# Expert weight-unit loads shared between the SP and GpSimd DMA queues, in both MoE layers

A Trainium2 kernel in raw Bass, reviewed for correctness before it was run.

## The reference

~~~python
import jax
import jax.numpy as jnp
from jax import lax
import numpy as np
D_MODEL = 1024
BATCH = 1
SEQ = 256
DEPTH = 2
CHUNK = 64
Q_BLOCK = 128
N_A_LAYERS = DEPTH // 2
N_B_LAYERS = DEPTH - N_A_LAYERS
CONV_WIDTH = 31
N_HEADS = 8
QK_NOPE_DIM = 128
QK_ROPE_DIM = 64
QK_DIM = QK_NOPE_DIM + QK_ROPE_DIM
V_HEAD_DIM = 128
KV_LORA_RANK = D_MODEL // 4
Q_LORA_RANK = 3 * KV_LORA_RANK // 2
ROPE_THETA = 10000.0
SOFTMAX_SCALE = QK_DIM ** -0.5
N_GROUPS = 4
EXPERTS_PER_GROUP = 8
N_EXPERTS = N_GROUPS * EXPERTS_PER_GROUP
TOP_K_IN_GROUP = 2
D_EXPERT = D_MODEL // 2
EPS = 1e-6
MASK_VALUE = -1e30
kernel_name = "conv_mla_yoco_hier_moe_block"
def rms_norm(x, g):
    xf = x.astype(jnp.float32)
    y = xf * lax.rsqrt(jnp.mean(xf * xf, axis=-1, keepdims=True) + EPS)
    return (y * g.astype(jnp.float32)).astype(x.dtype)
def layer_norm(x, g, b):
    xf = x.astype(jnp.float32)
    mu = jnp.mean(xf, axis=-1, keepdims=True)
    var = jnp.mean(jnp.square(xf - mu), axis=-1, keepdims=True)
    y = (xf - mu) * lax.rsqrt(var + EPS)
    return (y * g.astype(jnp.float32) + b.astype(jnp.float32)).astype(x.dtype)
def rope_tables(positions):
    inv_freq = ROPE_THETA ** (-jnp.arange(0, QK_ROPE_DIM, 2, dtype=jnp.float32) / QK_ROPE_DIM)
    ang = positions.astype(jnp.float32)[..., None] * inv_freq
    return jnp.cos(ang)[:, :, None, :], jnp.sin(ang)[:, :, None, :]
def rope_tail(x, cos, sin):
    x_nope = x[..., :QK_NOPE_DIM]
    xr = x[..., QK_NOPE_DIM:].astype(jnp.float32)
    x1, x2 = jnp.split(xr, 2, axis=-1)
    rot = jnp.concatenate([x1 * cos - x2 * sin, x1 * sin + x2 * cos], axis=-1)
    return jnp.concatenate([x_nope, rot.astype(x.dtype)], axis=-1)
def conformer_conv_module(h, norm_g, pw1_w, pw1_b, dw_w, dw_b, ln_g, ln_b, pw2_w, pw2_b):
    hn = rms_norm(h, norm_g)
    a, gate = jnp.split(hn @ pw1_w + pw1_b, 2, axis=-1)
    u = a * jax.nn.sigmoid(gate)
    u = lax.conv_general_dilated(
        u, dw_w[:, None, :].astype(u.dtype), window_strides=(1,),
        padding=[(CONV_WIDTH - 1, 0)],
        dimension_numbers=('NWC', 'WIO', 'NWC'),
        feature_group_count=D_MODEL) + dw_b
    u = jax.nn.silu(layer_norm(u, ln_g, ln_b))
    return u @ pw2_w + pw2_b
def shared_mla_kv(h, kv_norm_g, w_dkv, kv_latent_g, w_kr, w_ukv, k_norm_g, cos, sin):
    B, S, _ = h.shape
    hn = rms_norm(h, kv_norm_g)
    c_kv = rms_norm(hn @ w_dkv, kv_latent_g)
    kv = (c_kv @ w_ukv).reshape(B, S, N_HEADS, QK_NOPE_DIM + V_HEAD_DIM)
    k_nope, v = kv[..., :QK_NOPE_DIM], kv[..., QK_NOPE_DIM:]
    k_rope = hn @ w_kr
    k = jnp.concatenate(
        [k_nope, jnp.broadcast_to(k_rope[:, :, None, :], (B, S, N_HEADS, QK_ROPE_DIM))], axis=-1)
    k = rope_tail(rms_norm(k, k_norm_g), cos, sin)
    return k, v
def chunk_causal_attention(q, k, v):
    B, S, H, Dqk = q.shape
    n_blk = S // Q_BLOCK
    qb = q.reshape(B, n_blk, Q_BLOCK, H, Dqk).transpose(1, 0, 3, 2, 4)
    key_chunk = jnp.arange(S) // CHUNK
    def one_block(args):
        q_blk, blk = args
        q_chunk = (blk * Q_BLOCK + jnp.arange(Q_BLOCK)) // CHUNK
        allowed = key_chunk[None, :] <= q_chunk[:, None]
        s = jnp.einsum('bhqd,bkhd->bhqk', q_blk, k).astype(jnp.float32) * SOFTMAX_SCALE
        s = jnp.where(allowed, s, MASK_VALUE)
        p = jax.nn.softmax(s, axis=-1).astype(v.dtype)
        return jnp.einsum('bhqk,bkhd->bqhd', p, v)
    out = lax.map(one_block, (qb, jnp.arange(n_blk)))
    return out.transpose(1, 0, 2, 3, 4).reshape(B, S, H, v.shape[-1])
def mla_attention_layer(h, k, v, norm_g, w_dq, q_latent_g, w_uq, q_norm_g, w_o, cos, sin):
    B, S, _ = h.shape
    hn = rms_norm(h, norm_g)
    c_q = rms_norm(hn @ w_dq, q_latent_g)
    q = (c_q @ w_uq).reshape(B, S, N_HEADS, QK_DIM)
    q = rope_tail(rms_norm(q, q_norm_g), cos, sin)
    o = chunk_causal_attention(q, k, v)
    return o.reshape(B, S, N_HEADS * V_HEAD_DIM) @ w_o
def hierarchical_moe(h, norm_g, w_group, b_group, w_router, b_router, w_gate_up, w_down):
    B, S, D = h.shape
    xt = rms_norm(h, norm_g).reshape(B * S, D)
    g_prob = jax.nn.softmax((xt @ w_group + b_group).astype(jnp.float32), axis=-1)
    g_idx = jnp.argmax(g_prob, axis=-1)
    g_w = jnp.take_along_axis(g_prob, g_idx[:, None], axis=-1)
    e_logits = (xt @ w_router + b_router).astype(jnp.float32).reshape(-1, N_GROUPS, EXPERTS_PER_GROUP)
    e_logits = jnp.take_along_axis(e_logits, g_idx[:, None, None], axis=1)[:, 0]
    e_prob = jax.nn.softmax(e_logits, axis=-1)
    top_p, top_i = lax.top_k(e_prob, TOP_K_IN_GROUP)
    top_p = top_p / jnp.sum(top_p, axis=-1, keepdims=True)
    expert_id = g_idx[:, None] * EXPERTS_PER_GROUP + top_i
    gates = jnp.sum(jax.nn.one_hot(expert_id, N_EXPERTS, dtype=jnp.float32)
                    * (g_w * top_p)[..., None], axis=1).astype(xt.dtype)
    def expert_step(acc, ex):
        w_gu, w_d, g = ex
        a, b = jnp.split(xt @ w_gu, 2, axis=-1)
        return acc + ((jax.nn.silu(a) * b) @ w_d) * g[:, None], None
    y, _ = lax.scan(expert_step, jnp.zeros_like(xt), (w_gate_up, w_down, gates.T))
    return y.reshape(B, S, D)
def setup_inputs(seed: int = 0) -> dict:
    key = jax.random.key(seed)
    ks = iter(jax.random.split(key, 40))
    def nrm(shape, scale):
        return jax.random.normal(next(ks), shape, jnp.float32) * scale
    def gain(shape):
        return 1.0 + nrm(shape, 0.05)
    D, NA, NB, L = D_MODEL, N_A_LAYERS, N_B_LAYERS, DEPTH
    x = nrm((BATCH, SEQ, D), 1.0)
    offsets = jax.random.randint(next(ks), (BATCH, 1), 0, 64) * CHUNK
    positions = (jnp.arange(SEQ, dtype=jnp.int32)[None, :] + offsets).astype(jnp.int32)
    return {
        "x": x,
        "positions": positions,
        "a_norm_g": gain((NA, D)),
        "a_pw1_w": nrm((NA, D, 2 * D), D ** -0.5),
        "a_pw1_b": nrm((NA, 2 * D), 0.01),
        "a_dw_w": nrm((NA, CONV_WIDTH, D), CONV_WIDTH ** -0.5),
        "a_dw_b": nrm((NA, D), 0.01),
        "a_ln_g": gain((NA, D)),
        "a_ln_b": nrm((NA, D), 0.01),
        "a_pw2_w": nrm((NA, D, D), D ** -0.5),
        "a_pw2_b": nrm((NA, D), 0.01),
        "kv_norm_g": gain((D,)),
        "w_dkv": nrm((D, KV_LORA_RANK), D ** -0.5),
        "kv_latent_g": gain((KV_LORA_RANK,)),
        "w_kr": nrm((D, QK_ROPE_DIM), D ** -0.5),
        "w_ukv": nrm((KV_LORA_RANK, N_HEADS * (QK_NOPE_DIM + V_HEAD_DIM)), KV_LORA_RANK ** -0.5),
        "k_norm_g": gain((QK_DIM,)),
        "b_norm_g": gain((NB, D)),
        "w_dq": nrm((NB, D, Q_LORA_RANK), D ** -0.5),
        "q_latent_g": gain((NB, Q_LORA_RANK)),
        "w_uq": nrm((NB, Q_LORA_RANK, N_HEADS * QK_DIM), Q_LORA_RANK ** -0.5),
        "q_norm_g": gain((NB, QK_DIM)),
        "w_o": nrm((NB, N_HEADS * V_HEAD_DIM, D), (N_HEADS * V_HEAD_DIM) ** -0.5),
        "ffn_norm_g": gain((L, D)),
        "w_group": nrm((L, D, N_GROUPS), D ** -0.5),
        "b_group": nrm((L, N_GROUPS), 0.01),
        "w_router": nrm((L, D, N_EXPERTS), D ** -0.5),
        "b_router": nrm((L, N_EXPERTS), 0.01),
        "w_gate_up": nrm((L, N_EXPERTS, D, 2 * D_EXPERT), D ** -0.5),
        "w_down": nrm((L, N_EXPERTS, D_EXPERT, D), D_EXPERT ** -0.5),
    }
def reference(x, positions, a_norm_g, a_pw1_w, a_pw1_b, a_dw_w, a_dw_b, a_ln_g, a_ln_b, a_pw2_w, a_pw2_b,
              kv_norm_g, w_dkv, kv_latent_g, w_kr, w_ukv, k_norm_g,
              b_norm_g, w_dq, q_latent_g, w_uq, q_norm_g, w_o,
              ffn_norm_g, w_group, b_group, w_router, b_router, w_gate_up, w_down):
    cos, sin = rope_tables(positions)
    h = x
    k_shared = None
    v_shared = None
    for layer in range(DEPTH):
        if layer < N_A_LAYERS:
            i = layer
            h = h + conformer_conv_module(h, a_norm_g[i], a_pw1_w[i], a_pw1_b[i], a_dw_w[i], a_dw_b[i],
                                          a_ln_g[i], a_ln_b[i], a_pw2_w[i], a_pw2_b[i])
        else:
            i = layer - N_A_LAYERS
            if i == 0:
                k_shared, v_shared = shared_mla_kv(h, kv_norm_g, w_dkv, kv_latent_g, w_kr, w_ukv,
                                                   k_norm_g, cos, sin)
            h = h + mla_attention_layer(h, k_shared, v_shared, b_norm_g[i], w_dq[i], q_latent_g[i],
                                        w_uq[i], q_norm_g[i], w_o[i], cos, sin)
        h = h + hierarchical_moe(h, ffn_norm_g[layer], w_group[layer], b_group[layer], w_router[layer],
                                 b_router[layer], w_gate_up[layer], w_down[layer])
    return h
_drawn_inputs = setup_inputs
def setup_inputs(seed=0):
    import zlib
    import numpy as np
    out = dict(_drawn_inputs(seed))
    spreads = {}
    factors = {'a_pw1_b': 4.057,
     'a_ln_b': 4.956,
     'a_pw2_b': 2.751,
     'kv_latent_g': 2.836,
     'k_norm_g': 4.324,
     'b_norm_g': 3.982,
     'q_latent_g': 3.818,
     'q_norm_g': 3.104,
     'b_group': 3.074,
     'b_router': 3.521}
    for name, (base, spread) in spreads.items():
        noise = np.random.default_rng([zlib.crc32(name.encode()), seed]).standard_normal(out[name].shape)
        drawn = base * np.exp(spread * noise) if base else spread * noise
        out[name] = jnp.asarray(drawn.astype(out[name].dtype))
    for name, factor in factors.items():
        out[name] = (out[name] * factor).astype(out[name].dtype)
    return out
~~~

## The kernel before

This version passed the check below.

Parts that the change does not touch are left out, as marked.

~~~python
from contextlib import ExitStack
import numpy as np
import concourse.bass as bass
from concourse import mybir
ALU = mybir.AluOpType
ACT = mybir.ActivationFunctionType
F32 = mybir.dt.float32
F32R = mybir.dt.float32r
I32 = mybir.dt.int32
AX_X = mybir.AxisListType.X
P = 128
EPS = 1e-6
NEG = 1e30
CAP = 32
SIDE = 4
QUAD = SIDE * CAP
ROPE_THETA = 10000.0
CHUNK = 64
GROUPS = 4
SLOTS = 10
def trunk_kernel(nc: bass.Bass, a, out):
    _, S, D = a["x"].shape
    L, NE, _, FF2 = a["w_gate_up"].shape
    F = FF2 // 2
    TT = S // P
    KD = D // P
    KF = F // P
    CW = a["a_dw_w"].shape[1]
    PAD = CW - 1
    RKV = a["w_dkv"].shape[1]
    RQ = a["w_dq"].shape[2]
    ROPE = a["w_kr"].shape[1]
    HR = ROPE // 2
    QK = a["k_norm_g"].shape[0]
    NOPE = QK - ROPE
    H = a["w_uq"].shape[2] // QK
    DV = a["w_o"].shape[1] // H
    EG = NE // GROUPS
    NR = GROUPS + NE
    PASSES = -(-S // CAP)
    QUADS = NE // SIDE
    ROUNDS = QUADS * (PASSES - 1) + 1
    HALF = 512
    assert TT == 2 and D == 2 * HALF and NOPE == P and DV == P and QUAD == P and KF * P == F and NE == 32
    with ExitStack() as ctx:
        def sb(name, shape, dt=F32):
            return ctx.enter_context(nc.sbuf_tensor(name, shape, dt))
        def sem(name):
            return ctx.enter_context(nc.semaphore(name))
        bank = [ctx.enter_context(nc.psum_tensor(f"bank{i}", [P, HALF], F32)) for i in range(8)]
        UNIT = 4 * D
# ... lines 52 to 69 left out
        NC_ = PASSES * NE + SIDE
# ... lines 71 to 160 left out
        ON_DVE, ON_POOL, ON_PE, SHARED, SPLIT = (0, 2, 3, 5), (1, 4), 6, 7, 16
        PRODUCTS = 10
        SUMS = [(ON_POOL[0], cv[:, ON_POOL[0], :], side[0], 0), (ON_POOL[1], cv[:, ON_POOL[1], :], side[1], 0), (SHARED, side[2], side[3], SPLIT)]
# ... lines 164 to 204 left out
        ):
            first = at
            for name, ap, n in parts:
                spots[name] = at
                if name.startswith("ffn_norm_p"):
                    for half in range(2):
                        loads.append((at - first + 4 * half, 4, ap[half * HALF:(half + 1) * HALF].rearrange("(p k) -> k p", k=4)))
                else:
                    loads.append((at - first, n, ap.rearrange("(k p) -> k p", p=P)))
                at += n
        N_EARLY, N_ROWS = 4 * KD, at
        GU = KD
        UNITS = KD + KF
        EARLY = UNITS * (QUADS - 1)
        slot_order = ((9, 0, 1, 2, 3, 6, 8, 4, 5, 7), (5, 4, 3, 2, 0, 1, 6, 7, 8, 9))
        turn_last = [(EARLY % SLOTS + (u - 2)) % SLOTS for u in range(UNITS)]
        turn_last[0:2] = turn_last[6:8]
        assert EARLY % SLOTS == 4 and UNITS == SLOTS + 2
        def slot_of(l, g):
            return slot_order[l][g % SLOTS]
        def slot_last(l, u):
            return slot_order[l][turn_last[u]]
        def landed_last(u, i):
            before = sum(1 for g in range(EARLY) if g % SLOTS == turn_last[u])
            again = turn_last.count(turn_last[u])
            return 16 * again * i + 16 * (before + (1 if u in (6, 7) else 0) + 1)
        def by_blocks(n):
            return n != 0
        def col(name, k=0, n=1):
# ... lines 234 to 236 left out
        def sc_junk(i, n):
            return arena[:, 9216 + i * HALF:9216 + i * HALF + n]
        def head_block(n):
            kind, t, hg = n // 4, (n % 4) // 2, n % 2
# ... lines 241 to 263 left out
        xT2_ready = sem("xT2_ready")
        pw1_done, sg_ready, u_ready, u_zero = sem("pw1_done"), sem("sg_ready"), sem("u_ready"), sem("u_zero")
        mean_set = sem("mean_set")
        tap_done, diag_ready, pe_conv_done = sem("tap_done"), sem("diag_ready"), sem("pe_conv_done")
        product_ready, pool_added, conv_dve, conv_act = sem("product_ready"), sem("pool_added"), sem("conv_dve"), sem("conv_act")
        mean_done, diff_ready = sem("mean_done"), sem("diff_ready")
        sq_ready, var_done, lstd_ready, dn_ready = sem("sq_ready"), sem("var_done"), sem("lstd_ready"), sem("dn_ready")
        c_ready, pw2_done, hb_ready = sem("c_ready"), sem("pw2_done"), sem("hb_ready")
        logits_done = sem("logits_done")
        gexp_in, gexp_ready, eexp_in, eexp_ready = sem("gexp_in"), sem("gexp_ready"), sem("eexp_in"), sem("eexp_ready")
        mask_ready, pos_done, rounds_ready = sem("mask_ready"), sem("pos_done"), sem("rounds_ready")
        count_done = sem("count_done")
        E = []
        for l in range(L):
            e = {n: sem(f"{n}_{l}") for n in (
                "gate_done", "used", "half_done", "pick_ready", "pw_ready", "g_done", "xs_ready", "silu_done", "hid_ready",
                "hT_done", "hidT_ready", "back_done", "pwT_ready", "y_ready", "s_done", "s_added")}
            e["unit_in"] = [sem(f"unit_in{i}_{l}") for i in range(SLOTS)]
            E.append(e)
        w_c, w_uq, w_ukv, w_o = sem("w_c"), sem("w_uq"), sem("w_ukv"), sem("w_o")
        ang_ready, trig = sem("ang_ready"), sem("trig")
        c_done, csq, crms_ready, cn_ready = sem("c_done"), sem("csq"), sem("crms_ready"), sem("cn_ready")
        ctr_done, cT_ready = sem("ctr_done"), sem("cT_ready")
        kvmm_done, kv_evac, qmm_done, q_evac = sem("kvmm_done"), sem("kv_evac"), sem("qmm_done"), sem("q_evac")
        kr_ready = sem("kr_ready")
        kss_ready, krms_ready, k_ready = sem("kss_ready"), sem("krms_ready"), sem("k_ready")
# ... lines 290 to 292 left out
        ptr_done, pT_dve, pT_act = sem("ptr_done"), sem("pT_dve"), sem("pT_act")
        o_done, o_dve, o_act, wo_done = sem("o_done"), sem("o_dve"), sem("o_act"), sem("wo_done")
        out_done = sem("out_done")
        block = ctx.enter_context(nc.Block())
        @block.sync
        def _(sp):
            x_t = a["x"][0].rearrange("(t p) d -> p t d", p=P)
            for t in range(TT):
                sp.dma_start(h[:, t, :], x_t[:, t, :]).then_inc(x_in[t], 16)
            pw1 = a["a_pw1_w"][0].rearrange("(k p) c -> p k c", p=P)
            def pw1_in(i):
                c0 = (i % 2) * D + (i // 2) * 2 * P
                sp.dma_start(pw1_sb[i], pw1[:, :, c0:c0 + 2 * P]).then_inc(w_pw1[i], 16)
            pw1_in(0)
            pw1_in(1)
            sp.dma_start(pw2_b_row, a["a_pw2_b"].to_broadcast([P, D])).then_inc(small_in, 16)
            sp.dma_start(inv_freq[:, :], a["inv_freq"].to_broadcast([P, HR])).then_inc(pos_in, 16)
            sp.dma_start(pos_i[:, :], a["positions"][0].rearrange("(t p) -> p t", p=P), allow_slow_non_contiguous=True).then_inc(pos_in, 16)
            for i in range(2, KD):
                pw1_in(i)
            for r, n, ap in late_rows:
                sp.dma_start(rows_b[r:r + n, :], ap, allow_slow_non_contiguous=True).then_inc(late_in, 16)
            for i in range(2):
                sp.dma_start(pw2_sb[i], a["a_pw2_w"][0].rearrange("(k p) c -> p k c", p=P)[:, :, i * HALF:(i + 1) * HALF]
                             ).then_inc(w_pw2[i], 16)
            for l in range(L):
                sp.dma_start(wr[:, l, :, 0:GROUPS], a["w_group"][l].rearrange("(k p) g -> p k g", p=P)).then_inc(small2_in, 16)
                sp.dma_start(wr[:, l, :, GROUPS:NR], a["w_router"][l].rearrange("(k p) g -> p k g", p=P)).then_inc(small2_in, 16)
                sp.dma_start(br[:, l, 0:GROUPS], a["b_group"][l:l + 1].to_broadcast([P, GROUPS])).then_inc(small2_in, 16)
                sp.dma_start(br[:, l, GROUPS:NR], a["b_router"][l:l + 1].to_broadcast([P, NE])).then_inc(small2_in, 16)
            sp.dma_start(qk_gr[:, 0, :], a["k_norm_g"][NOPE:QK].unsqueeze(0).to_broadcast([P, ROPE])).then_inc(small2_in, 16)
            sp.dma_start(qk_gr[:, 1, :], a["q_norm_g"][0:1, NOPE:QK].to_broadcast([P, ROPE])).then_inc(small2_in, 16)
            def unit_dma(l, slot, u, ex, blocks):
                src = a["w_gate_up"][l] if u < GU else a["w_down"][l]
                if blocks:
                    r0 = (u // SIDE) * HALF if u < GU else 0
                    src = src[bass.ds(ex + u % SIDE, 1), r0:r0 + HALF, :].rearrange("e (p k) c -> (e p) k c", k=4)
                else:
                    r0 = (u if u < GU else u - GU) * P
                    src = src[bass.ds(ex, SIDE), r0:r0 + P, :].rearrange("e p c -> p e c")
                sp.dma_start(unit_sb[slot], src).then_inc(E[l]["unit_in"][slot], 16)
            def unit_free(e, n, u, blocks):
                sp.wait_ge(e["used"], UNITS * n + (u // 2 * 2 + 2 if blocks else u + 1))
            def experts(l, first):
                e = E[l]
                for g in range(EARLY):
                    if g < SLOTS:
                        first(g)
                    else:
                        unit_free(e, (g - SLOTS) // UNITS, (g - SLOTS) % UNITS, by_blocks((g - SLOTS) // UNITS))
                    unit_dma(l, slot_of(l, g), g % UNITS, SIDE * (g // UNITS), by_blocks(g // UNITS))
                sp.wait_ge(rounds_ready, l + 1)
                n_last = sp.value_load(rounds_i[0:1, 0:1], min_val=1, max_val=ROUNDS)
                with sp.Fori(0, n_last) as i:
                    for u in range(UNITS):
                        if u in (6, 7):
                            unit_free(e, i + (QUADS - 1), u - 6, True)
                        else:
                            unit_free(e, i + (QUADS - 2), u + 6 if u < 2 else u, True)
                        unit_dma(l, slot_last(l, u), u, (i + (QUADS - 1)) % QUADS * SIDE, u < GU)
                return n_last
            def first_after_conv(g):
                if 1 <= g < 5:
                    sp.wait_ge(pw1_done, 2 * g)
                if g == 5:
                    sp.wait_ge(mean_done, 1)
                    sp.wait_ge(ang_ready, 1)
                if g == 7:
                    sp.wait_ge(pw2_done, 3)
                if g == 8:
                    sp.wait_ge(pw2_done, 4)
            last = experts(0, first_after_conv) + (QUADS - 2)
            unit_free(E[0], last, 6, True)
            sp.dma_start(w_dq_sb, a["w_dq"][0].rearrange("(k p) c -> p k c", p=P)).then_inc(w_c, 16)
            sp.dma_start(w_dkvr_sb[:, :, 0:RKV], a["w_dkv"].rearrange("(k p) c -> p k c", p=P)).then_inc(w_c, 16)
            sp.dma_start(w_dkvr_sb[:, :, RKV:RKV + ROPE], a["w_kr"].rearrange("(k p) c -> p k c", p=P)).then_inc(w_c, 16)
            sp.dma_start(w_uq_sb, a["w_uq"][0].rearrange("(k p) c -> p k c", p=P)).then_inc(w_uq, 16)
            unit_free(E[0], last, UNITS - 1, True)
            sp.dma_start(w_ukv_sb, a["w_ukv"].rearrange("(k p) c -> p k c", p=P)).then_inc(w_ukv, 16)
            sp.dma_start(w_o_sb, a["w_o"][0].rearrange("(k p) c -> p k c", p=P)).then_inc(w_o, 16)
            def first_after_attention(g):
                if g == 0:
                    sp.wait_ge(c_done, 4)
                if g == 1:
                    sp.wait_ge(qmm_done, 6)
                if g == 3:
                    sp.wait_ge(kvmm_done, 8)
                if g == 4:
                    sp.wait_ge(wo_done, 4)
            last = experts(1, first_after_attention) + (QUADS - 2)
            out_t = out[0].rearrange("(t p) d -> p t d", p=P)
            for j in range(4):
                tt, hf = j // 2, j % 2
                sp.wait_ge(E[1]["s_added"], 4 * last + (j + 1))
                sp.dma_start(out_t[:, tt, hf * HALF:(hf + 1) * HALF], h[:, tt, hf * HALF:(hf + 1) * HALF]).then_inc(out_done, 16)
            sp.wait_ge(out_done, 64)
        @block.gpsimd
        def _(pool):
            nc.gpsimd.memset(ident[:, :], 0.0).then_inc(zeroed, 1)
            nc.gpsimd.memset(upto[:, :], 1.0).then_inc(zeroed, 1)
            nc.gpsimd.memset(mask[:, :], 0.0).then_inc(zeroed, 1)
            pool.wait_ge(zeroed, 3)
            nc.gpsimd.affine_select(out=ident[:, :], in_=ident[:, :], compare_op=ALU.not_equal, fill=1.0, base=0,
                                    pattern=[[-1, P]], channel_multiplier=1).then_inc(const_ready, 1)
            nc.gpsimd.affine_select(out=upto[:, :], in_=upto[:, :], compare_op=ALU.is_ge, fill=0.0, base=0,
                                    pattern=[[1, P]], channel_multiplier=-1).then_inc(const_ready, 1)
            nc.gpsimd.memset(mask[0:CHUNK, S - CHUNK:S], -NEG).then_inc(const_ready, 1)
            nc.gpsimd.memset(ones[:, :], 1.0).then_inc(const_ready, 1)
            nc.gpsimd.memset(eps_c[:, :], EPS).then_inc(const_ready, 1)
            nc.gpsimd.memset(slot[:, :, :], -1.0).then_inc(const_ready, 1)
            nc.gpsimd.iota(iota_i[:, :], pattern=[[1, CAP]], base=0, channel_multiplier=0).then_inc(const_ready, 1)
            nc.gpsimd.memset(u_sb[:, :, 0:PAD], 0.0).then_inc(u_zero, 1)
            pool.wait_ge(small_in, 16)
            pool.wait_ge(xn_ready, 2)
            for t in range(TT):
                nc.gpsimd.tensor_tensor(h[:, t, :], h[:, t, :], pw2_b_row, ALU.add).then_inc(hb_ready, 1)
            pool.wait_ge(tr_done, 4)
            nc.gpsimd.memset(mean_w, 1.0 / D).then_inc(mean_set, 1)
            made, j = 0, 0
            for b, (m, acc, other, w0) in enumerate(SUMS):
                for i in range(CW - w0):
                    made += 1
                    if i >= 2:
                        pool.wait_ge(product_ready, made)
                        if i >= 4:
                            pool.wait_ge(pool_added, added_count(j - 2))
                        dst = acc if i % 2 == 0 else other
                        nc.gpsimd.tensor_tensor(dst, dst, product_buf(j % PRODUCTS), ALU.add).then_inc(pool_added, 1)
                        j += 1
                pool.wait_ge(pool_added, sums_done(b) - 1)
                nc.gpsimd.tensor_tensor(acc, acc, other, ALU.add).then_inc(pool_added, 1)
        @block.scalar
        def _(act):
            for r, n, ap in early_rows:
                act.dma_start(rows_a[r:r + n, :], ap).then_inc(rows_in, 16)
            for r, n in ((0, 16), (16, CW - 16)):
                act.dma_start(dw_rows[r:r + n, :], a["a_dw_w"][0][r:r + n, :]).then_inc(rows_in, 16)
            act.wait_ge(const_ready, 7)
            nc.scalar.activation(warm[:, :], eps_c[:, :], ACT.Sqrt)
            for t in range(TT):
                act.wait_ge(x_in[t], 16)
                nc.scalar.activation(xn[:, t, :], h[:, t, :], ACT.Square, accum_out=ss[:, t:t + 1]).then_inc(a_ssq, 1)
                act.wait_ge(a_ssq, t + 1)
                nc.scalar.activation(rms[:, t:t + 1], ss[:, t:t + 1], ACT.Sqrt, scale=1.0 / D, bias=eps_c[:, :]).then_inc(a_rms, 1)
            def norm(i, added, base=0):
                for t in range(TT):
                    act.wait_ge(added, base + (2 * t + 2))
                    nc.scalar.activation(xn[:, t, :], h[:, t, :], ACT.Square,
                                         accum_out=ss[:, t:t + 1]).then_inc(ssq, 1)
                act.wait_ge(ssq, 2 * i)
                nc.scalar.activation(rms[:, 0:2], ss[:, 0:2], ACT.Sqrt, scale=1.0 / D, bias=eps_c[:, :]).then_inc(rms_ready, 1)
            act.wait_ge(cols_ready, 1)
            made, diags = iter(range(sum(CW - w0 for _, _, _, w0 in SUMS))), iter(range(CW))
            made_buffered = [0]
            def product(p):
                b = 0
                while p >= CW - SUMS[b][3]:
                    p, b = p - (CW - SUMS[b][3]), b + 1
                m, acc, other, w0 = SUMS[b]
                w = w0 + p
                if p == 0:
                    act.wait_ge(u_ready, m + 1)
                if p < 2:
                    dst = acc if p == 0 else other
                else:
                    j = made_buffered[0]
                    made_buffered[0] += 1
                    if j >= PRODUCTS:
                        act.wait_ge(pool_added, added_count(j - PRODUCTS))
                    dst = product_buf(j % PRODUCTS)
                if w == 0:
                    nc.scalar.activation(dst, u_sb[:, m, w:w + S], ACT.Identity, scale=dwT[:, m, w:w + 1],
                                         bias=col("dw_b", m)).then_inc(product_ready, 1)
                else:
                    nc.scalar.activation(dst, u_sb[:, m, w:w + S], ACT.Copy, scale=dwT[:, m, w:w + 1]).then_inc(product_ready, 1)
            for m in range(KD):
                act.wait_ge(pw1_done, m + 1)
                if m >= 2:
                    act.wait_ge(u_ready, m - 1)
# ... lines 472 to 495 left out
            nc.scalar.activation(warm[:, :], eps_c[:, :], ACT.Sqrt)
            def experts(l):
                e = E[l]
                norm(1 + 2 * l, h_ready[1 + 2 * l])
# ... lines 500 to 507 left out
                def quad(n):
# ... lines 509 to 514 left out
                    for b in range(2):
                        if b == 0:
                            act.wait_ge(e["half_done"], n + 1)
                        else:
                            act.wait_ge(e["used"], UNITS * n + UNITS)
                        nc.scalar.copy(y_sb[:, b * HALF:(b + 1) * HALF], bank[2 + b][:, :]).then_inc(e["y_ready"], 1)
                act.wait_ge(rounds_ready, l + 1)
                n_last = act.value_load(rounds_i[0:1, 0:1], min_val=1, max_val=ROUNDS)
                for n in range(QUADS - 1):
                    quad(n)
                    if l == 0 and n == 1:
                        act.wait_ge(ang_ready, 1)
                        nc.scalar.activation(sin[:, :, :], ang[:, :, :], ACT.Sin).then_inc(trig, 1)
                        nc.scalar.activation(cos[:, :, :], ang[:, :, :], ACT.Sin, scale=0.5).then_inc(trig, 1)
                with act.Fori(0, n_last) as i:
                    quad(i + (QUADS - 1))
                return n_last + (QUADS - 2)
            last = experts(0)
            norm(2, E[0]["s_added"], 4 * last)
            for b in range(4):
# ... lines 535 to 542 left out
            for t in range(TT):
                act.wait_ge(c_done, t + 1)
                nc.scalar.activation(sc_junk(t, RQ), bank[6 + t][:, 0:RQ], ACT.Square, scale=rn[:, t:t + 1],
                                     accum_out=ss[:, 2 + t:3 + t]).then_inc(csq, 1)
            act.wait_ge(csq, 2)
            nc.scalar.activation(rms[:, 2:4], ss[:, 2:4], ACT.Sqrt, scale=1.0 / RQ, bias=eps_c[:, :]).then_inc(crms_ready, 1)
            for t in range(TT):
                act.wait_ge(c_done, 3 + t)
                nc.scalar.activation(sc_junk(2 + t, RKV), bank[4 + t][:, 0:RKV], ACT.Square, scale=rn[:, t:t + 1],
                                     accum_out=ss[:, t:t + 1]).then_inc(csq, 1)
# ... lines 553 to 565 left out
            for t in range(TT):
                for ch in range(4):
                    act.wait_ge(kvmm_done, 4 * t + ch + 1)
                    src = bank[4 + ch][:, :].rearrange("p (h w d) -> p h w d", h=2, w=2)
                    for w in range(2):
                        i = t * H + 2 * ch + w
                        nc.scalar.activation(arena[:, 9216 + i * NOPE:9216 + (i + 1) * NOPE], src[:, w, 0, :], ACT.Square,
                                             accum_out=ss_h[:, 0, i:i + 1]).then_inc(kss_ready, 1)
                    nc.scalar.copy(k_tok[:, t, 2 * ch:2 * ch + 2, :], src[:, :, 0, :])
                    nc.scalar.copy(v_tok[:, t, 2 * ch:2 * ch + 2, :], src[:, :, 1, :]).then_inc(kv_evac, 1)
                act.wait_ge(kss_ready, (t + 1) * H)
                nc.scalar.activation(r_h[:, 0, t * H:(t + 1) * H], ss_h[:, 0, t * H:(t + 1) * H], ACT.Sqrt, scale=1.0 / QK,
# ... lines 578 to 586 left out
            for t in range(TT):
# ... lines 588 to 596 left out
                nc.scalar.copy(oT[:, 4:8, t * P:(t + 1) * P], bank[1][:, :].rearrange("p (h q) -> p h q", h=4)).then_inc(o_act, 1)
            experts(1)
        @block.tensor
        def _(pe):
# ... lines 601 to 606 left out
            ins.then_inc(cols_tr, 1)
            def across(b, src):
                t, kh = b // 2, b % 2
                for j in range(4):
# ... lines 611 to 622 left out
            for m in range(KD):
                if m >= 4:
                    pe.wait_ge(u_ready, m - 3)
                for part in range(2):
                    if m % 2 == 0:
                        pe.wait_ge(w_pw1[m + part], 16)
                    for k in range(KD):
                        ins = nc.tensor.matmul(bank[4 + m % 4][:, part * S:(part + 1) * S],
                                               pw1_sb[2 * (m // 2) + part][:, k, (m % 2) * P:(m % 2 + 1) * P],
                                               xT[:, k, :], start=(k == 0), stop=(k == KD - 1))
                ins.then_inc(pw1_done, 1)
                if m == KD - 2:
                    pe.wait_ge(late_in, 16 * len(late_rows))
# ... lines 636 to 645 left out
            for i, m in enumerate(order):
# ... lines 647 to 654 left out
                ins = nc.tensor.matmul(bank[3][:, 0:S], mean_w, cv[:, m, :], start=(i == 0), stop=(i == KD - 1))
            ins.then_inc(mean_done, 1)
            for t in range(TT):
                for m in range(KD):
# ... lines 659 to 662 left out
            def pw2(t, hf):
                pe.wait_ge(w_pw2[hf], 16)
                for k in range(KD):
                    pe.wait_ge(c_ready, KD * t + k + 1)
                    ins = nc.tensor.matmul(bank[4 + 2 * t + hf][:, :], cv[:, k, t * P:(t + 1) * P], pw2_sb[hf][:, k, :],
                                           start=(k == 0), stop=(k == KD - 1))
                ins.then_inc(pw2_done, 1)
            def logits(l, t):
                for k in range(KD):
# ... lines 672 to 689 left out
            logits(0, 1)
            def experts(l):
                e = E[l]
                pe.wait_ge(mask_ready, l + 1)
                nc.tensor.matmul(bank[5][:, 0:NE], upto[:, :], picked[:, 0, :], start=True, stop=True)
                nc.tensor.matmul(bank[5][:, NE:2 * NE], ones[:, :], picked[:, 0, :], start=True, stop=False)
                nc.tensor.matmul(bank[5][:, NE:2 * NE], upto[:, :], picked[:, 1, :], start=False, stop=True).then_inc(pos_done, 1)
                nc.tensor.matmul(bank[6][:, 0:NE], ones[:, :], picked[:, 0, :], start=True, stop=False)
                nc.tensor.matmul(bank[6][:, 0:NE], ones[:, :], picked[:, 1, :], start=False, stop=True).then_inc(count_done, 1)
                def gather(n, blocks):
                    pe.wait_ge(e["pick_ready"], n + 1)
                    for k in range(KD):
# ... lines 702 to 705 left out
                        if k % 4 == 3:
                            ins.then_inc(e["g_done"], 1)
                def gate_up(landed, blocks):
                    for g in range(4 if blocks else GU):
                        sides = (2 * (g % 2), 2 * (g % 2) + 1) if blocks else range(SIDE)
# ... lines 711 to 714 left out
                        for k in range(4 * (g // 2), 4 * (g // 2) + 4) if blocks else (g,):
                            for b in range(2):
# ... lines 717 to 720 left out
                                if b == 0 and k == GU - 1 and s == SIDE - 1:
                                    ins.then_inc(e["gate_done"], 1)
                        ins.then_inc(e["used"], 2 if blocks else 1)
                def hidden_across(n, blocks):
                    pe.wait_ge(e["hid_ready"], n + 1)
                    for k in range(KF):
# ... lines 727 to 729 left out
                def weights_back(n):
# ... lines 731 to 733 left out
                    ins.then_inc(e["back_done"], 1)
                def down(n, landed, blocks):
                    pe.wait_ge(e["hidT_ready"], n + 1)
                    for g in range(2 if blocks else KF):
# ... lines 738 to 742 left out
                        for k in range(KF) if blocks else (g,):
                            for b in range(2):
# ... lines 745 to 748 left out
                                if b == 0 and k == KF - 1 and s == SIDE - 1:
                                    ins.then_inc(e["half_done"], 1)
                        ins.then_inc(e["used"], 2 if blocks else 1)
                def scatter(n, first):
                    pe.wait_ge(e["pwT_ready"], n + 1)
                    for j in range(4):
# ... lines 755 to 759 left out
                        nc.tensor.matmul(bank[6 + j % 2][:, :], pwT[:, t * P:(t + 1) * P], y_sb[:, hf * HALF:(hf + 1) * HALF],
                                         start=True, stop=True).then_inc(e["s_done"], 1)
                def unit_landed(g):
                    pe.wait_ge(e["unit_in"][slot_of(l, g)], 16 * (g // SLOTS + 1))
                    return unit_sb[slot_of(l, g)]
                def last_landed(u, i):
                    pe.wait_ge(e["unit_in"][slot_last(l, u)], landed_last(u, i))
                    return unit_sb[slot_last(l, u)]
                def quad(n, landed, first=False, end=False):
                    pe.wait_ge(e["xs_ready"], 2 * n + 2)
                    gate_up(landed, not first)
# ... lines 771 to 776 left out
                gather(0, False)
                pe.wait_ge(rounds_ready, l + 1)
                n_last = pe.value_load(rounds_i[0:1, 0:1], min_val=1, max_val=ROUNDS)
                for n in range(QUADS - 1):
# ... lines 781 to 786 left out
            pe.wait_ge(w_c, 48)
            def latents_across(src, t_banks, n):
                for k in range(n):
                    for t in range(TT):
# ... lines 791 to 795 left out
            for t in range(TT):
                for k in range(KD):
                    ins = nc.tensor.matmul(bank[6 + t][:, 0:RQ], xT[:, k, t * P:(t + 1) * P], w_dq_sb[:, k, :],
                                           start=(k == 0), stop=(k == KD - 1))
                ins.then_inc(c_done, 1)
            pe.wait_ge(xT2_ready, 4)
            for t in range(TT):
                for k in range(KD):
                    ins = nc.tensor.matmul(bank[4 + t][:, 0:RKV + ROPE], xT2[:, k, t * P:(t + 1) * P], w_dkvr_sb[:, k, :],
                                           start=(k == 0), stop=(k == KD - 1))
                ins.then_inc(c_done, 1)
                if t == 0:
                    pe.wait_ge(cn_ready, 2)
# ... lines 809 to 811 left out
            for i in range(6):
# ... lines 813 to 818 left out
                for k in range(RQ // P):
                    ins = nc.tensor.matmul(bank[i % 4][:, :], cqT[:, k, t * P:(t + 1) * P],
                                           w_uq_sb[:, k, ch * HALF:(ch + 1) * HALF], start=(k == 0), stop=(k == RQ // P - 1))
                ins.then_inc(qmm_done, 1)
            pe.wait_ge(w_ukv, 16)
            pe.wait_ge(cT_ready, 3)
            for i in range(8):
# ... lines 826 to 828 left out
                for k in range(RKV // P):
                    ins = nc.tensor.matmul(bank[4 + i % 4][:, :], ckvT[:, k, t * P:(t + 1) * P],
                                           w_ukv_sb[:, k, ch * HALF:(ch + 1) * HALF], start=(k == 0), stop=(k == RKV // P - 1))
                ins.then_inc(kvmm_done, 1)
            pe.wait_ge(q_evac, 6)
            for n in range(16):
# ... lines 835 to 860 left out
            for t in range(TT):
# ... lines 862 to 880 left out
                for hf in range(2):
                    for hh in range(H):
                        ins = nc.tensor.matmul(bank[wo_bank(2 * t + hf)][:, :], oT[:, hh, t * P:(t + 1) * P],
                                               w_o_sb[:, hh, hf * HALF:(hf + 1) * HALF], start=(hh == 0), stop=(hh == H - 1))
                    ins.then_inc(wo_done, 1)
            norm(h_ready[3])
            for t in range(TT):
# ... lines 888 to 891 left out
        def _(dve):
            dve_n = [0]
            V = nc.vector
# ... lines 895 to 921 left out
            MAGIC = 1.5 * 2.0 ** 23
            TWO_PI = 2.0 * np.pi
# ... lines 924 to 939 left out
            PI_IN = float(np.nextafter(np.float32(np.pi), np.float32(0)))
            V.tensor_scalar(ang[:, :, :], ang[:, :, :], PI_IN, -PI_IN, ALU.min, ALU.max).then_inc(ang_ready, 1)
            dve.wait_ge(u_zero, 1)
            def glu(m):
# ... lines 944 to 949 left out
            for n, m in enumerate(ON_DVE + (SHARED,)):
# ... lines 951 to 980 left out
                if n == 3:
                    dve.wait_ge(cols_tr, 2)
                    V.tensor_copy(cols[:, N_EARLY:N_ROWS], bank[3][:, 0:N_ROWS - N_EARLY]).then_inc(cols_ready, 1)
            dve.wait_ge(mean_done, 1)
            for t in range(TT):
                for g in range(2):
# ... lines 987 to 997 left out
            def add_conv(j):
                t, hf = j // 2, j % 2
                dve.wait_ge(pw2_done, j + 1)
                V.tensor_tensor(h[:, t, hf * HALF:(hf + 1) * HALF], bank[4 + j][:, :], h[:, t, hf * HALF:(hf + 1) * HALF],
                                ALU.add).then_inc(h_ready[1], 1)
# ... lines 1003 to 1009 left out
            def experts(l):
                e = E[l]
                inverse_rms(1 + 2 * l)
                G = GROUPS
# ... lines 1014 to 1046 left out
                def by_slot(x):
                    return x.rearrange("p t (s c) -> p t s c", s=SIDE)
                def one_hot(n, first=False):
                    if not first:
                        dve.wait_ge(e["pw_ready"], n)
                    V.tensor_tensor(by_slot(pick), iota[:, :].unsqueeze(1).unsqueeze(1).to_broadcast([P, TT, SIDE, CAP]),
                                    side_slots(slot, n), ALU.is_equal).then_inc(e["pick_ready"], 1)
                def gated(n, q):
                    dve.wait_ge(e["pick_ready"], n + 1)
# ... lines 1056 to 1061 left out
                def hidden(n):
                    dve.wait_ge(e["silu_done"], n + 1)
                    dve.wait_ge(e["used"], UNITS * n + GU)
                    V.tensor_tensor(hid, sil, bank[1][:, :], ALU.mult).then_inc(e["hid_ready"], 1)
                def add_scattered(j, n, added):
                    t, hf = j // 2, j % 2
                    dve.wait_ge(e["s_done"], 4 * n + (j + 1))
                    V.tensor_tensor(h[:, t, hf * HALF:(hf + 1) * HALF], bank[6 + j % 2][:, :],
                                    h[:, t, hf * HALF:(hf + 1) * HALF], ALU.add).then_inc(added, 1)
                one_hot(0, first=True)
                dve.wait_ge(count_done, l + 1)
                link(V.tensor_reduce(cmx[:, 0:1], bank[6][:, 0:NE], AX_X, ALU.max))
                link(V.tensor_scalar(cmx[:, 2:1 + PASSES], fills[:, 1:PASSES], cmx[:, 0:1], float(QUADS), ALU.is_le, ALU.mult))
                link(V.tensor_reduce(cmx[:, 0:1], cmx[:, 2:1 + PASSES], AX_X, ALU.add))
                V.tensor_scalar(rounds_i[:, :], cmx[:, 0:1], 1.0, None, ALU.add).then_inc(rounds_ready, 1)
                tokens_in(0, f"ffn_norm_g{l}")
                for q in range(1, PASSES):
# ... lines 1079 to 1090 left out
                link(V.tensor_tensor(oh1[:, :, :], oh1[:, :, :], oh2[:, :, :], ALU.add))
                dve.wait_ge(rounds_ready, l + 1)
                n_last = dve.value_load(rounds_i[0:1, 0:1], min_val=1, max_val=ROUNDS)
                def quad(n, q, first=False):
                    if not first:
                        dve.wait_ge(e["back_done"], n)
# ... lines 1097 to 1129 left out
            V.tensor_scalar(ss_kr[:, :], ss_kr[:, :], 1.0 / QK, EPS, ALU.mult, ALU.add).then_inc(kr_ready, 1)
            def rotate(dst, src, shape, tmp):
                def like(x):
                    return x if len(shape) == 3 else x.unsqueeze(2).to_broadcast([P, TT, H, HR])
# ... lines 1134 to 1143 left out
            def q_out(i):
                t, ch = i // 3, i % 3
                dve.wait_ge(qmm_done, i + 1)
                V.tensor_copy(q_tok[:, t, ch * HALF:(ch + 1) * HALF], bank[i % 4][:, :]).then_inc(q_evac, 1)
            q_out(0)
            q_out(1)
# ... lines 1150 to 1202 left out
            def add_attention(t):
                for hf in range(2):
                    dve.wait_ge(wo_done, 2 * t + hf + 1)
                    V.tensor_tensor(h[:, t, hf * HALF:(hf + 1) * HALF], bank[wo_bank(2 * t + hf)][:, :],
                                    h[:, t, hf * HALF:(hf + 1) * HALF], ALU.add).then_inc(h_ready[3], 1)
            masked(0)
            link(masked(1))
# ... lines 1210 to 1226 left out
_INS = ["x", "positions", "a_norm_g", "a_pw1_w", "a_pw1_b", "a_dw_w", "a_dw_b", "a_ln_g", "a_ln_b", "a_pw2_w", "a_pw2_b",
        "kv_norm_g", "w_dkv", "kv_latent_g", "w_kr", "w_ukv", "k_norm_g", "b_norm_g", "w_dq", "q_latent_g", "w_uq",
        "q_norm_g", "w_o", "ffn_norm_g", "w_group", "b_group", "w_router", "b_router", "w_gate_up", "w_down"]
def kernel(**inputs):
# ... lines 1231 to 1236 left out
    def declare(name, a):
        arrays[f"in_{name}_dram"] = a
        args[name] = nc.dram_tensor(f"in_{name}_dram", a.shape, _mybir.dt.from_np(a.dtype), kind="ExternalInput").ap()
# ... lines 1240 to 1245 left out
    out = nc.dram_tensor("out_0_dram", shape, F32, kind="ExternalOutput").ap()
# ... lines 1247 to 1250 left out
~~~

## The change

The expert weights stream through ten SBUF slots, and until now SP issued every unit load. This version gives even-numbered units to SP and odd-numbered units to GpSimd, which is idle once its convolution sums are done, so two sequencers share the issue time and the waits. Each side repeats the same slot map, the `used` back-pressure waits, the run-time round count and the first-use gates `first_after_conv` and `first_after_attention`. The tensor engine's waits and the `unit_in` semaphores stay as they were.

~~~diff
--- before.py
+++ after.py
@@ -334,18 +334,18 @@
             def unit_free(e, n, u, blocks):
                 sp.wait_ge(e["used"], UNITS * n + (u // 2 * 2 + 2 if blocks else u + 1))
             def experts(l, first):
                 e = E[l]
-                for g in range(EARLY):
+                for g in range(0, EARLY, 2):
                     if g < SLOTS:
                         first(g)
                     else:
                         unit_free(e, (g - SLOTS) // UNITS, (g - SLOTS) % UNITS, by_blocks((g - SLOTS) // UNITS))
                     unit_dma(l, slot_of(l, g), g % UNITS, SIDE * (g // UNITS), by_blocks(g // UNITS))
                 sp.wait_ge(rounds_ready, l + 1)
                 n_last = sp.value_load(rounds_i[0:1, 0:1], min_val=1, max_val=ROUNDS)
                 with sp.Fori(0, n_last) as i:
-                    for u in range(UNITS):
+                    for u in range(0, UNITS, 2):
                         if u in (6, 7):
                             unit_free(e, i + (QUADS - 1), u - 6, True)
                         else:
                             unit_free(e, i + (QUADS - 2), u + 6 if u < 2 else u, True)
@@ -420,8 +420,58 @@
                         nc.gpsimd.tensor_tensor(dst, dst, product_buf(j % PRODUCTS), ALU.add).then_inc(pool_added, 1)
                         j += 1
                 pool.wait_ge(pool_added, sums_done(b) - 1)
                 nc.gpsimd.tensor_tensor(acc, acc, other, ALU.add).then_inc(pool_added, 1)
+            def unit_dma(l, slot, u, ex, blocks):
+                src = a["w_gate_up"][l] if u < GU else a["w_down"][l]
+                if blocks:
+                    r0 = (u // SIDE) * HALF if u < GU else 0
+                    src = src[bass.ds(ex + u % SIDE, 1), r0:r0 + HALF, :].rearrange("e (p k) c -> (e p) k c", k=4)
+                else:
+                    r0 = (u if u < GU else u - GU) * P
+                    src = src[bass.ds(ex, SIDE), r0:r0 + P, :].rearrange("e p c -> p e c")
+                pool.dma_start(unit_sb[slot], src).then_inc(E[l]["unit_in"][slot], 16)
+            def unit_free(e, n, u, blocks):
+                pool.wait_ge(e["used"], UNITS * n + (u // 2 * 2 + 2 if blocks else u + 1))
+            def experts(l, first):
+                e = E[l]
+                for g in range(1, EARLY, 2):
+                    if g < SLOTS:
+                        first(g)
+                    else:
+                        unit_free(e, (g - SLOTS) // UNITS, (g - SLOTS) % UNITS, by_blocks((g - SLOTS) // UNITS))
+                    unit_dma(l, slot_of(l, g), g % UNITS, SIDE * (g // UNITS), by_blocks(g // UNITS))
+                pool.wait_ge(rounds_ready, l + 1)
+                n_last = pool.value_load(rounds_i[0:1, 0:1], min_val=1, max_val=ROUNDS)
+                with pool.Fori(0, n_last) as i:
+                    for u in range(1, UNITS, 2):
+                        if u in (6, 7):
+                            unit_free(e, i + (QUADS - 1), u - 6, True)
+                        else:
+                            unit_free(e, i + (QUADS - 2), u + 6 if u < 2 else u, True)
+                        unit_dma(l, slot_last(l, u), u, (i + (QUADS - 1)) % QUADS * SIDE, u < GU)
+                return n_last
+            def first_after_conv(g):
+                if 1 <= g < 5:
+                    pool.wait_ge(pw1_done, 2 * g)
+                if g == 5:
+                    pool.wait_ge(mean_done, 1)
+                    pool.wait_ge(ang_ready, 1)
+                if g == 7:
+                    pool.wait_ge(pw2_done, 3)
+                if g == 8:
+                    pool.wait_ge(pw2_done, 4)
+            def first_after_attention(g):
+                if g == 0:
+                    pool.wait_ge(c_done, 4)
+                if g == 1:
+                    pool.wait_ge(qmm_done, 6)
+                if g == 3:
+                    pool.wait_ge(kvmm_done, 8)
+                if g == 4:
+                    pool.wait_ge(wo_done, 4)
+            experts(0, first_after_conv)
+            experts(1, first_after_attention)
         @block.scalar
         def _(act):
             for r, n, ap in early_rows:
                 act.dma_start(rows_a[r:r + n, :], ap).then_inc(rows_in, 16)
~~~

## The check

The check is the build for the chip, then a run in the instruction-level simulator with its race detector on. The run must end, and the outputs must be finite and agree with the reference within bounds. The ways it can end:

A. it passes
B. a data race: two accesses to the same memory (SBUF, PSUM or DRAM) that nothing orders, a PSUM bank conflict among them
C. a semaphore race: a wait that different increments can meet, or an increment or clear that is not ordered with a wait and can change what the wait sees
D. deadlock or hang: instructions wait on each other for ever, whether the build finds the cycle, the simulator stops, or the run times out
E. NaN or inf turns up in an output or on the way
F. wrong values: finite, but they differ from the reference by more than the check allows
G. a read of memory that was never written or still holds another tile's data, or an access out of bounds
H. the build refuses the kernel: no space, an operand or instruction that the hardware rules do not allow, or a check of the builder such as low-precision accumulation
I. the chip stops the program with an error

## The review, before the run

**First fill of the slots (least trusted).** Before the change, one SP stream walked `g` from 0 to 9. A gate at one `g` therefore also covered every later `g` that has no gate of its own. Waiting happens on the issuing sequencer, and DMA engines do not wait on semaphores (the Trainium skill, "DMA: Bandwidth & Descriptors"). An SP wait therefore holds back nothing issued by Pool, and the reverse.

Layer 0, `slot_order[0] = (9, 0, 1, 2, 3, 6, 8, 4, 5, 7)`:
- SP runs g = 0, 2, 4, 6, 8. At g=6 (slot 8) no branch of `first_after_conv` matches.
- The `if g == 5:` wait on `mean_done` and `ang_ready` is now only on Pool. SP's last wait is `pw1_done` 8, from g=4.
- Slot 8 may thus be overwritten while the convolution still runs. The aliases are in omitted lines, but the old order placed slot 8 behind the end of the convolution.
- Pool at g=9 (slot 7) holds only `pw2_done` 3. The wait for 4 sits at g=8, on SP.

Layer 1, `slot_order[1] = (5, 4, 3, 2, 0, 1, ...)`. A unit is `4 * D` = 4096 floats, so sizes settle this one:
- `w_uq_sb` is 3 × 1536 = 4608 floats and must span two slots. The old gates free slot 5 at `c_done` 4, and slots 4 and 3 at `qmm_done` 6, which fits `w_uq` lying across 3 and 4.
- SP's g=2 loads slot 3 after only `c_done` 4, because `if g == 1:` now runs only on Pool. The q matmuls that read `w_uq_sb` come after `c_done` 4 on PE, and nothing orders them before this DMA.
- `w_o_sb` is 8 × 1024 = 8192 floats, two slots, apparently 0 and 1. Pool's g=5 loads slot 1 holding `qmm_done` 6 and `kvmm_done` 8. `wo_done` 4 is waited for at g=4, on SP only. The output-projection matmuls may still be reading.
- Pool's g=7 and g=9 (slots 7 and 9) lack `wo_done` too.

No other wait closes these. For g < SLOTS the code calls `first(g)` instead of `unit_free`. These are unordered DMA writes against compute accesses, which the race detector should report before any value comparison. Layer 0 slot 8 is the likely first site.

**`unit_in` counts: safe.** SLOTS is 10 and UNITS is 12, both even, and EARLY = 84. `turn_last[u]` is (u+2) mod 10 for u ≥ 2, and 8 and 9 for u = 0, 1, so parity is kept. Within a layer each slot is always loaded by one engine, semaphores are per layer, and `landed_last` still counts every load.

**Reuse after the first fill: safe.** Each engine runs `unit_free` for each of its own units. PE raises `used` after its unit_in wait and matmuls. For units 6 and 7, `u - 6` gives `used` ≥ 12n + 2 on either engine.

**Attention weight loads on SP: safe.** They wait for `used` through gate-up unit 7 and then through unit 11. That also covers Pool's loads, since PE waited for those first.

**`rounds_i`: safe.** Pool reads it after `rounds_ready`. DVE's layer 1 rewrite depends on PE consuming Pool loads issued after that read, and the round count is at least 1.

**Deadlock: none found.** Pool's convolution sums precede its loads, and no convolution step needs a weight unit. Pool's layer 1 gates need SP's attention weights, whose waits are on `used`, fed by loads already issued.

**Legality.** These are plain copies with contiguous last dims and a run-time expert index. GpSimd may issue plain DMAs. The remaining doubt is descriptor scratch, because this is the first GpSimd DMA in the shown code and the construction lines are omitted.

**Shapes and numerics.** Source slices, rearranges and dtypes match the SP copies, so only timing differs.

Chances: A 5%, B 82%, C 2%, D 2%, E 1%, F 3%, G 1%, H 3%, I 1%.

Forecast: B.

## The result

The version failed with a data race.

~~~text
RaceCondition: Single-core race (core 0)
WRITE(zone) without proper synchronization with prior op READ(zone) which is PE instruction #155, but this WRITE is only synchronized with PE instructions through #154. The current op is SDMA packets on HWDGE queue of SP (qSPDynamicHW) engines 0,1,2,3,4,5,6,7,8,9,10,11,12,13,14,15 (#42 on engine 0).
Prior Instruction I-1863 :  PE Matmult wait:S[diag_ready]>=1 out=[dt.float32@bank2_set:[[512, 128], [1, 256]]] in=[dt.float32@zone_set+1716:[[18688, 128], [1, 256]], dt.float32@zone_set+8192:[[18688, 128], [1, 128]]] start_tensor_calc=True stop_tensor_calc=False tile_size=(128, 128) tile_position=(0, 0) 
Current Instruction I-96 :  SP DMACopy out=[dt.float32@zone_set+8192:[[18688, 128], [1024, 4], [1, 1024]]] in=[dt.float32@in_w_gate_up_dram_set+786432:[[1024, 128], [1048576, 4], [1, 1024]]] queue=qSPDynamicHW mode=Copy oob_is_err=True cce_op=AluOpType.bypass single_packet=False ant_dge_precooked=True  update:S[unit_in8_0]+=16
  F
~~~

## The repair

A later version passed the same check. Against the failing version:

~~~diff
--- before.py
+++ after.py
@@ -331,18 +331,20 @@
                     r0 = (u if u < GU else u - GU) * P
                     src = src[bass.ds(ex, SIDE), r0:r0 + P, :].rearrange("e p c -> p e c")
                 sp.dma_start(unit_sb[slot], src).then_inc(E[l]["unit_in"][slot], 16)
             def unit_free(e, n, u, blocks):
                 sp.wait_ge(e["used"], UNITS * n + (u // 2 * 2 + 2 if blocks else u + 1))
             def experts(l, first):
                 e = E[l]
                 for g in range(0, EARLY, 2):
                     if g < SLOTS:
+                        if g > 0:
+                            first(g - 1)
                         first(g)
                     else:
                         unit_free(e, (g - SLOTS) // UNITS, (g - SLOTS) % UNITS, by_blocks((g - SLOTS) // UNITS))
                     unit_dma(l, slot_of(l, g), g % UNITS, SIDE * (g // UNITS), by_blocks(g // UNITS))
                 sp.wait_ge(rounds_ready, l + 1)
                 n_last = sp.value_load(rounds_i[0:1, 0:1], min_val=1, max_val=ROUNDS)
                 with sp.Fori(0, n_last) as i:
                     for u in range(0, UNITS, 2):
                         if u in (6, 7):
@@ -430,18 +432,20 @@
                     r0 = (u if u < GU else u - GU) * P
                     src = src[bass.ds(ex, SIDE), r0:r0 + P, :].rearrange("e p c -> p e c")
                 pool.dma_start(unit_sb[slot], src).then_inc(E[l]["unit_in"][slot], 16)
             def unit_free(e, n, u, blocks):
                 pool.wait_ge(e["used"], UNITS * n + (u // 2 * 2 + 2 if blocks else u + 1))
             def experts(l, first):
                 e = E[l]
                 for g in range(1, EARLY, 2):
                     if g < SLOTS:
+                        if g > 0:
+                            first(g - 1)
                         first(g)
                     else:
                         unit_free(e, (g - SLOTS) // UNITS, (g - SLOTS) % UNITS, by_blocks((g - SLOTS) // UNITS))
                     unit_dma(l, slot_of(l, g), g % UNITS, SIDE * (g // UNITS), by_blocks(g // UNITS))
                 pool.wait_ge(rounds_ready, l + 1)
                 n_last = pool.value_load(rounds_i[0:1, 0:1], min_val=1, max_val=ROUNDS)
                 with pool.Fori(0, n_last) as i:
                     for u in range(1, UNITS, 2):
                         if u in (6, 7):
~~~

## Which parts matter

Each of these was run through the same check:

- only the part of the repair at lines 340 to 340 (from `first(g)`) of the failing version: failed with a data race, as before
- only the part of the repair at lines 439 to 439 (from `first(g)`) of the failing version: failed with a data race, as before

## Why

**The fault.** In the old stream, SP walked `for g in range(EARLY):`, so a gate in `first_after_conv` held back its own `g` and every later one. The change splits that walk into `for g in range(0, EARLY, 2):` on SP and `for g in range(1, EARLY, 2):` on GpSimd. Each engine still calls only `first(g)` for its own units. Gates at odd `g` vanish from SP's stream, and gates at even `g` from Pool's.

**The message, counted out.** The racing write updates `S[unit_in8_0]`, which is slot 8 of layer 0. `slot_order[0]` is `(9, 0, 1, 2, 3, 6, 8, 4, 5, 7)`, so slot 8 is g=6. The source offset agrees: u=6 starts at row 6 × 128 = 768, and 768 × 1024 = 786432, as in `in_w_gate_up_dram_set+786432`. The issuing queue is `qSPDynamicHW`.

SP's gates before that load are:
- g=0: none.
- g=2: `pw1_done` 4.
- g=4: `pw1_done` 8.
- g=6: no branch matches.

The wait on `mean_done` sits under `if g == 5:`, which only Pool now executes.

The prior read is a PE matmul that waits for `diag_ready` and takes its 128-column operand at `zone_set+8192`. The DMA writes from that same offset. This is a diagonal tap matrix of the convolution, lying at the start of slot 8.

The tool says that the write is ordered with PE only through #154, while the reader is #155. That fits `pw1_done` 8 being the last PE event SP had waited for, with the tap matmul next on PE. The number of #154 itself cannot be counted, because PE lines are omitted.

**What the repair does.** Both loops call `first(g - 1)` before `first(g)`. SP then passes the gates of 0, 1, 2, 3, 4, 5 before its load at g=6, so it waits for `mean_done`. The mean matmuls follow the tap matmuls in PE's order. Likewise Pool passes every even gate up to its own `g`. Each engine again holds every gate that the single stream held, so this is a real ordering and not a silenced check.

The guard `if g > 0` does no work of its own. Pool's `g` is always odd, and `first(-1)` would match no branch on SP.

**Both halves are needed.** With only line 340 (SP) repaired, the check still fails with a data race, so Pool's stream has an unordered access of its own. With only line 439 (Pool) repaired it also fails. That is expected, since SP's g=6 then has the gates it had in the failing version.

**Not settled.** The location of the race with only SP repaired is not printed. From the code, Pool lacks `pw2_done` 4 at layer 0 g=9. In layer 1 it lacks `wo_done` 4 at g=5, 7 and 9. On SP in layer 1, g=2 lacks `qmm_done` 6 in the failing version, but not with SP's line repaired. The slot aliases that would decide among these are in omitted lines, and the printed failure stops in layer 0.

## On a chip

It can do harm: the load of expert weights can overwrite the diagonal tap matrix before PE has read it, and the convolution would then give wrong numbers, most likely with no error. The Trainium skill, "DMA: Bandwidth & Descriptors", says that a DMA's semaphore wait happens only on the sequencer that issues it, so Pool's wait on `mean_done` holds nothing back on SP. How often the write would win on silicon is not run.

## The review in hindsight

The review forecast B and named the site that the tool reported: SP, g=6, slot 8 of layer 0. The step that decided it was to list each engine's gates separately and notice that "the `if g == 5:` wait on `mean_done` and `ang_ready` is now only on Pool." The source offset 786432 in the message confirms u=6.

It also named gaps on Pool's side: `pw2_done` 4 missing at layer 0 g=9 and `wo_done` 4 missing at layer 1 g=5. The run with only SP's line repaired shows that Pool's stream does race somewhere. Which of those gaps it is remains unprinted, so the layer 1 placement of `w_uq` and `w_o`, inferred from sizes and old gates, is still an inference.

The doubt about descriptor scratch for GpSimd DMAs is closed as far as this check goes: the repaired version issues the same DMAs from Pool and passes.

## What to carry to other kernels

When one engine's DMA stream is split over two issuing engines, write out the full list of waits that each engine has passed before each of its transfers. A wait in a single in-order stream also protects every later transfer, and that cover is lost on the engine that no longer executes it. Check both halves: here, restoring the gates on SP alone or on Pool alone still left a data race. Matching semaphore counts and correct steady-state reuse say nothing about the first fill, where other gates stand in for the free-slot wait.
